# A change to a kernel

A Trainium2 kernel in raw Bass. Each change is traced through the code before it is run; then its result is given, and at the end why.

## The inputs

From the reference program:

~~~python
D_MODEL = 1024
BATCH = 1
SEQ = 512
DEPTH = 2
CHUNK = 64
HEAD_DIM = 64
N_HEADS = (D_MODEL // 2) // HEAD_DIM
N_KV_HEADS = N_HEADS // 4
Q_PER_KV = N_HEADS // N_KV_HEADS
ATTN_WIDTH = N_HEADS * HEAD_DIM
KV_WIDTH = N_KV_HEADS * HEAD_DIM
WINDOW = 128
WINDOW_CHUNKS = WINDOW // CHUNK
POOL_WINDOWS = (2, 4, 8, 16)
POOL_GROUPS = len(POOL_WINDOWS)
POOL_WIDTH = D_MODEL // 2
POOL_GROUP_DIM = POOL_WIDTH // POOL_GROUPS
D_FF = ((8 * D_MODEL // 3 + 255) // 256) * 256
IN_WIDTH = ATTN_WIDTH + 2 * KV_WIDTH + POOL_WIDTH + 2 * D_MODEL
ROPE_THETA = 10000.0
EPS = 1e-6
N_ADA = 9
kernel_name = "hybrid_swa_sink_pool_macaron_adaln"
_drawn_inputs = setup_inputs
def setup_inputs(seed: int = 0) -> dict:
    key = jax.random.key(seed)
    ks = jax.random.split(key, 20)
    f32 = jnp.float32
    def nrm(k, shape, scale):
        return jax.random.normal(k, shape, f32) * scale
    x = nrm(ks[0], (BATCH, SEQ, D_MODEL), 1.0)
    c = nrm(ks[1], (BATCH, D_MODEL), 1.0)
    start = jax.random.randint(ks[2], (BATCH, 1), 0, 64, dtype=jnp.int32) * CHUNK
    positions = start + jnp.arange(SEQ, dtype=jnp.int32)[None, :]
    return {
        "x": x,
        "c": c,
        "positions": positions,
        "w_ada": nrm(ks[3], (DEPTH, D_MODEL, N_ADA * D_MODEL), 0.5 * D_MODEL ** -0.5),
        "b_ada": nrm(ks[4], (DEPTH, N_ADA * D_MODEL), 0.02),
        "norm_g": 1.0 + nrm(ks[5], (DEPTH, 3, D_MODEL), 0.05),
        "w_ff1_up": nrm(ks[6], (DEPTH, D_MODEL, 2 * D_FF), D_MODEL ** -0.5),
        "w_ff1_down": nrm(ks[7], (DEPTH, D_FF, D_MODEL), D_FF ** -0.5),
        "w_in": nrm(ks[8], (DEPTH, D_MODEL, IN_WIDTH), D_MODEL ** -0.5),
        "q_norm_g": 1.0 + nrm(ks[9], (DEPTH, HEAD_DIM), 0.05),
        "k_norm_g": 1.0 + nrm(ks[10], (DEPTH, HEAD_DIM), 0.05),
        "sinks": nrm(ks[11], (DEPTH, N_HEADS), 0.5),
        "w_pool_grp": nrm(ks[12], (DEPTH, POOL_GROUPS, POOL_GROUP_DIM, POOL_GROUP_DIM), POOL_GROUP_DIM ** -0.5),
        "pool_scale": 1.0 + nrm(ks[13], (DEPTH, POOL_WIDTH), 0.1),
        "w_attn_o": nrm(ks[14], (DEPTH, ATTN_WIDTH, D_MODEL), ATTN_WIDTH ** -0.5),
        "w_pool_o": nrm(ks[15], (DEPTH, POOL_WIDTH, D_MODEL), POOL_WIDTH ** -0.5),
        "w_out": nrm(ks[16], (DEPTH, D_MODEL, D_MODEL), D_MODEL ** -0.5),
        "w_ff2_up": nrm(ks[17], (DEPTH, D_MODEL, 2 * D_FF), D_MODEL ** -0.5),
        "w_ff2_down": nrm(ks[18], (DEPTH, D_FF, D_MODEL), D_FF ** -0.5),
    }
def setup_inputs(seed=0):
    import zlib
    import numpy as np
    out = dict(_drawn_inputs(seed))
    spreads = {}
    factors = {'norm_g': 2.914, 'q_norm_g': 8.0, 'k_norm_g': 8.0, 'sinks': 8.0}
    for name, (base, spread) in spreads.items():
        noise = np.random.default_rng([zlib.crc32(name.encode()), seed]).standard_normal(out[name].shape)
        drawn = base * np.exp(spread * noise) if base else spread * noise
        out[name] = __import__('jax').numpy.asarray(drawn.astype(out[name].dtype))
    for name, factor in factors.items():
        out[name] = (out[name] * factor).astype(out[name].dtype)
    return out
~~~

## The kernel

This version passes the check below. Parts that the changes do not touch are left out, as marked.

~~~python
from contextlib import ExitStack
import numpy as np
import concourse.bass as bass
from concourse import mybir
F32 = mybir.dt.float32
F32R = mybir.dt.float32r
I32 = mybir.dt.int32
ALU = mybir.AluOpType
ACT = mybir.ActivationFunctionType
AX_X = mybir.AxisListType.X
P = 128
D = 1024
S = 512
DEPTH = 2
CHUNK = 64
N_CHUNKS = S // CHUNK
HEAD = 64
N_HEADS = 8
N_KV = 2
# ... lines 20 to 22 left out
D_FF = 2816
N_ADA = 9
EPS = 1e-6
ROPE_THETA = 10000.0
KT = D // P
JT = S // P
HALF_FT = D_FF // P // 2
ATTN_W = N_HEADS * HEAD
KV_W = N_KV * HEAD
POOL_W = D // 2
# ... lines 33 to 35 left out
STAGE_SLOTS, BANKS = 3, 5
STAGE_W = HALF_FT * 2 * P
HI_W = HALF_FT * P
AHEAD = 3
BLOCKS = 4
BLOCK_W = D // BLOCKS
# ... lines 42 to 45 left out
FF_TILES = 2 * HALF_FT + KT
# ... lines 47 to 50 left out
T_Y = T_GP + KT
T_OUT = T_Y + 2 * KT
MIX_TILES = T_OUT + KT
# ... lines 54 to 66 left out
FF_ADA = 3 * KT
ADA_PIECES = 3 * FF_ADA
FF_GROUPS = 3
ADA_GROUPS = 3 * FF_GROUPS
ADA_STEP = 3
SQ = 32
# ... lines 73 to 83 stand in the diff
ATT0 = T_P + 6
SOFT = 7 * N_CHUNKS
def soft_a(a):
    return 7 * a + 4
HALF = HEAD // 2
HEADS_W, HEADS_AT = 40, 8
K_ID, K_HEADS, K_FREQ, K_SIGN, K_CNT = 0, P, P + HEADS_W, P + HEADS_W + 1, P + HEADS_W + 2
# ... lines 91 to 97 left out
ROUND = 12582912.0
SIN_MAX = 3.1415925
# ... lines 100 to 112 left out
def trunk(nc, x, c, positions, w_ada, b_ada, norm_g, w_ff1_up, w_ff1_down, w_in, q_norm_g, k_norm_g,
          sinks, w_pool_grp, pool_scale, w_attn_o, w_pool_o, w_out, w_ff2_up, w_ff2_down, consts, out):
    ctx = ExitStack()
    with ctx:
        place = [nc.sbuf_base + (-nc.sbuf_base) % 64]
        def region(nbytes):
            at = place[0]
            place[0] += nbytes + (-nbytes) % 32
            return at
        def at(name, shape, dt, offset):
            return nc.alloc_sbuf_tensor_at(name, shape, dt, offset=offset)
        KB2 = S * 4
        r_stage = region(STAGE_SLOTS * STAGE_W * 4)
        r_hi = region(BANKS * HI_W * 4)
        r_x = region(KT * KB2)
        r_u = region(2 * KT * KB2)
        r_h = region(2 * HALF_FT * KB2)
        r_g = region(KT * KB2)
        r_e = region(4 * KB2)
        r_a = region(3 * (PAD + S) * 4)
        r_misc = region(7 * KB2)
# ... lines 134 to 139 left out
        x_rows = at("x_rows", [P, JT, D], F32, r_u)
        out_rows = at("out_rows", [P, JT, D], F32, r_u + KT * KB2)
        h_hi = at("h_hi", [P, HALF_FT, S], F32R, r_h)
        h_lo = at("h_lo", [P, HALF_FT, S], F32R, r_h + HALF_FT * KB2)
        LO = HALF_FT - KT
# ... lines 145 to 148 left out
        x_sq = [at(f"x_sq{i}", [P, D], F32, o) for i, o in enumerate((r_h + 5 * KT * BLOCK_W * 4, r_a))]
# ... lines 150 to 175 left out
        ada_stage = [at(f"ada_stage{i}", [P, D], F32, o) for i, o in enumerate((r_e, r_e + D * 4, r_a))]
        ada_acc = at("ada_acc", [P, D], F32, region(D * 4))
        ada_turned = at("ada_turned", [P, D // 2], F32, r_a + D * 4)
        ada_part = at("ada_part", [P, FF_GROUPS * ADA_SUMS], F32, region(FF_GROUPS * ADA_SUMS * 4))
        ada_quads = at("ada_quads", [SQ, 4, FF_GROUPS * ADA_SUMS], F32, region(4 * FF_GROUPS * ADA_SUMS * 4))
        block_rows = [at(f"block_rows{i}", [P, P], F32, r + 4 * KB2 + i * P * 4) for i in range(2)]
        consts_s = at("consts_s", [P, K_W], F32, region(K_W * 4))
        ones = at("ones", [P, 1], F32, region(32))
        rows = at("rows", [P, DEPTH, P], F32, r_g)
        c_rows = at("c_rows", [KT, P], F32, r_g + DEPTH * P * 4)
# ... lines 186 to 189 left out
        bias_t = at("bias_t", [P, START_TILES], F32, region(START_TILES * 4))
        x_ss = at("x_ss", [P, JT], F32, region(32))
        vec = at("vec", [P, DEPTH, N_ROWS], F32, region(DEPTH * N_ROWS * 4))
        lay = at("lay", [P, N_ROWS], F32, region(N_ROWS * 4))
        sink_all = at("sink_all", [P, DEPTH, 4], F32, region(DEPTH * 16))
        neg_sink = at("neg_sink", [P, 4], F32, region(32))
        c_act = at("c_act", [P, KT], F32, region(KT * 4))
        ada_sum = at("ada_sum", [P, N_ADA * KT], F32, region(N_ADA * KT * 4))
        shift_b = at("shift_b", [P, 3, 2, KT], F32, region(6 * KT * 4))
        gate_v = at("gate_v", [P, KT], F32, region(KT * 4))
        scale = at("scale", [P, 3, KT], F32, region(3 * KT * 4))
# ... lines 201 to 206 stand in the diff
        sink_d = at("sink_d", [P, 2, 4], F32, region(32))
        e_sum = at("e_sum", [P, 2, 4], F32, region(32))
        e_sink = at("e_sink", [P, 2, 4], F32, region(32))
        den = at("den", [P, 4], F32, region(32))
        inv_den = at("inv_den", [P, 4], F32, region(32))
        edge = at("edge", [P, PAD], F32, region(PAD * 4))
# ... lines 213 to 219 left out
        bank = [ctx.enter_context(nc.psum_tensor(f"bank{i}", [P, S], F32)) for i in range(BANKS)]
        ps5, ps6, ps7 = [ctx.enter_context(nc.psum_tensor(f"ps{i}", [P, S], F32)) for i in (5, 6, 7)]
        def out_bank(t):
            return (ps5, ps6, ps7, bank[2], bank[0], bank[1])[t % OUT_BANKS]
# ... lines 224 to 227 left out
        def sem(name):
            return ctx.enter_context(nc.semaphore(name))
# ... lines 230 to 248 left out
        silu_ready = sem("silu_ready")
        h_hi_ready = sem("h_hi_ready")
        h_lo_ready = sem("h_lo_ready")
        x_updated = sem("x_updated")
        squared = sem("squared")
# ... lines 254 to 259 stand in the diff
        u_lo_ready = sem("u_lo_ready")
        half_done = sem("half_done")
        gate_step = sem("gate_step")
        vec_step = sem("vec_step")
        ada_used = sem("ada_used")
        ada_summed = sem("ada_summed")
# ... lines 266 to 312 left out
        def tiles_before(l, i, half=0):
            return l * TILES + (0, 2 * FF_TILES, 2 * FF_TILES + MIX_TILES)[i] + half * FF_TILES
        def loads_before(l, i, half=0):
            per = (0, 2 * FF_LOADS, 2 * FF_LOADS + len(MIX_LOADS))
            return l * (LOADS // STAGE_SLOTS) + per[i] // STAGE_SLOTS + half * (FF_LOADS // STAGE_SLOTS)
        def x_before(l, i, half=0):
            return l * (2 * KT + 3 * HX) + (0, KT + HX, KT + 2 * HX)[i] + half * KT
        def event(l, i):
            return 3 * l + i
        def products_before(l, i, half):
            return l * 4 * HALF_FT + (0, 0, 2)[i] * HALF_FT + half * HALF_FT
        def pieces_before(l, i, half=0):
            return l * ADA_PIECES + (0, 2 * FF_ADA, 2 * FF_ADA)[i] + half * FF_ADA
        def turn_sets(l, i, half):
            if half:
                return [range(FF_GROUPS)] if i == 0 else []
            return [range(1), range(1, FF_GROUPS)] if i == 0 or l < DEPTH - 1 else [range(1)]
        def turns_before(l, i, half=0):
            return 5 * l + (0, 3, 3)[i] + 2 * half
        def ff_pieces(l, i, half):
            if i == 0:
                return FF_ADA
            return (FF_ADA if l < DEPTH - 1 else KT) * (1 - half)
        def groups_before(l, i, half=0):
# ... lines 337 to 343 stand in the diff
        def ff_load_of(n):
            return n // 2, n % 2
        MIX_LOAD_OF = {t + j: (i, j) for i, (t, k) in enumerate(MIX_LOADS) for j in range(k)}
        def depth(kind, n):
            if kind == "ff":
                return KT if n < 2 * HALF_FT or n >= FF_TILES else HALF_FT
            return QPK if T_Y <= n < T_OUT else KT
# ... lines 351 to 378 left out
        N_LATE = 16 * (2 * DEPTH + 1)
        block = ctx.enter_context(nc.Block())
        @block.sync
        def _(sp):
            def ff_half(l, i, half, up, down):
# ... lines 384 to 386 left out
                for n in range(FF_LOADS):
# ... lines 388 to 397 left out
                    elif n < HALF_FT:
                        up_load(up_v, l, half, n)
                    else:
                        m = 2 * (n - HALF_FT)
                        sp.dma_start(dst[:, :, :], down_v[l, :, half * HALF_FT:(half + 1) * HALF_FT, m * P:(m + 2) * P]
# ... lines 403 to 409 left out
            def up_load(up_v, l, half, n):
                s = n % STAGE_SLOTS
                dst = stage[s][:, :].rearrange("p (k c) -> p k c", c=2 * P)
                at = (half * HALF_FT + n) * P
# ... lines 414 to 416 left out
            def unit_load(u):
                src = w_ada.rearrange("l (k p) n -> l p k n", p=P)
                for i, (v, b) in enumerate(unit_blocks(u)):
                    sp.dma_start(ada_block[unit_at(u) + i][:, :, :],
                                 src[0, :, :, v * D + b * BLOCK_W:v * D + (b + 1) * BLOCK_W]).then_inc(unit_in[u], 16)
# ... lines 422 to 425 left out
            def ada_piece(l, i, half, a):
                g, k = divmod(a, KT)
# ... lines 428 to 434 left out
                sp.dma_start(ada_stage[a % ADA_SLOTS][:, :], src[l + (i > 0 and g > 0), k, :, v * D:(v + 1) * D]
                             ).then_inc(ada_in[a % ADA_SLOTS], 16)
            def mix(l):
# ... lines 438 to 441 left out
                for n, (t, k) in enumerate(MIX_LOADS):
# ... lines 443 to 446 left out
                    else:
                        last = sum(MIX_LOADS[n - STAGE_SLOTS]) - 1
# ... lines 449 to 457 left out
                    elif t == T_K:
# ... lines 459 to 465 left out
                    elif t < T_Y:
                        col = P_OFF + (t - T_P) * P
                        sp.dma_start(dst[:, :, 0:k * P], in_v[l, :, :, col:col + k * P]).then_inc(loaded[s], LOADED)
                    elif t < T_OUT:
# ... lines 470 to 475 left out
                    else:
                        sp.dma_start(dst[:, :, :], out_v[l, :, :, (t - T_OUT) * P:(t - T_OUT + 2) * P]
# ... lines 478 to 492 left out
            for l in range(DEPTH):
# ... lines 494 to 498 left out
            for t in range(2 * JT):
                h, j = divmod(t, JT)
                sp.wait_ge((turned_kept, turned_kept_act)[t % 2], t // 2 + 1)
                half = slice(h * D // 2, (h + 1) * D // 2)
# ... lines 503 to 505 left out
        def _(pool):
# ... lines 507 to 511 left out
            def window_sums(l, g):
# ... lines 513 to 516 left out
                for i in range(g + 1):
# ... lines 518 to 521 left out
                    nc.gpsimd.tensor_tensor(pool_s[i % 2][:, PAD:], src[:, PAD:], src[:, PAD - step:PAD + S - step],
                                            ALU.add).then_inc(pool_step, 1)
                    src = pool_s[i % 2]
            nc.gpsimd.memset(ones[:, :], 1.0).then_inc(pads_zeroed, 1)
# ... lines 526 to 529 left out
            for i in range(DEPTH):
# ... lines 531 to 533 left out
            for row, src in ((C_QG, q_norm_g), (C_KG, k_norm_g)):
                for i in range(DEPTH):
# ... lines 536 to 539 left out
            for l in range(DEPTH):
# ... lines 541 to 552 left out
                for half in range(2):
                    for n in range(FF_TILES - AHEAD * (l == DEPTH - 1 and half == 1)):
                        low_part("ff", tiles_before(l, 2, half), n + AHEAD)
        @block.scalar
        def _(act):
# ... lines 558 to 563 left out
            def square(e, step):
                m, frames = ((step, slice(0, S)) if step < KT - 2
                             else (KT - 2 + (step - KT) % 2, slice(0, FH) if step < KT else slice(FH, S)))
                act.wait_ge(x_updated, x_before(*divmod(e, 3)) - HX + step + 1)
                added = {KT - 1: KT - 2, KT: KT - 3, KT + 1: KT - 1}.get(step, step - 1)
                if added > 0:
# ... lines 570 to 584 stand in the diff
            def ff_half(l, i, half):
                tiles, loads = tiles_before(l, i, half), loads_before(l, i, half)
                for n in range(FF_TILES):
                    if tiles + n + AHEAD == START_TILES + 1:
                        act.wait_ge(bias_summed, 1)
                    if START_TILES < tiles + n + AHEAD < DEPTH * TILES:
                        round_weights("ff", tiles, loads, n + AHEAD)
                    if n < 2 * HALF_FT and n % 2 == 0:
# ... lines 593 to 599 left out
                            bias = bias_t[:, n:n + 1]
                        nc.scalar.activation(silu[:, j % 2, :], bank[n % BANKS][:, :], ACT.Silu, bias=bias
                                             ).then_inc(silu_ready, 1)
                    if l + i + half == 0 and n == 2:
                        positions_load()
                    if l + i + half == 0 and n == 15:
# ... lines 606 to 611 stand in the diff
                act.wait_ge(u_lo_ready, U_STEPS)
                act.dma_start(pos_i[:, :], positions[0].partition_broadcast(P)).then_inc(late_in, 16)
                with nc.allow_non_contiguous_dma(reason="eight sinks"):
                    for i in range(DEPTH):
                        for t in range(2):
                            act.dma_start(sink_all[t * CHUNK:(t + 1) * CHUNK, i, :],
                                          sinks[i].rearrange("(b t) -> t b", t=2)[t].partition_broadcast(CHUNK)
                                          ).then_inc(late_in, 16)
            def attend(l, a):
# ... lines 621 to 623 left out
                if a < N_CHUNKS:
                    keys = slice(0, CHUNK) if a == 0 else slice(0, 2 * CHUNK)
                    act.wait_ge(soft_step, l * SOFT + soft_a(a))
                    for b in range(4):
                        nc.scalar.activation(probs[a % 2][:, b, keys], ps5[:, b * P:(b + 1) * P][:, keys], ACT.Exp,
                                             scale=nw_y[:, 4 * a + b:4 * a + b + 1], bias=neg_max[:, a % 2, b:b + 1],
                                             accum_out=e_sum[:, a % 2, b:b + 1]).then_inc(exp_ready, 1)
                    nc.scalar.activation(e_sink[:, a % 2, :], sink_d[:, a % 2, :], ACT.Exp).then_inc(exp_ready, 1)
            def mix(l):
                tiles, loads = tiles_before(l, 1), loads_before(l, 1)
                for n in range(MIX_TILES):
# ... lines 635 to 649 left out
                    if T_P + 2 <= n <= T_P + 5:
                        g = n - T_P - 2
                        act.wait_ge(pool_grouped, l * 4 + g + 1)
                        nc.scalar.activation(h_hi[:, 4 + g, :], ps5[:, :], ACT.Copy, scale=lay[:, C_POOL + g:C_POOL + g + 1]
# ... lines 654 to 663 left out
                        if 3 <= g < KT:
                            act.wait_ge(k_ready, 2 * (l + 1))
                        nc.scalar.activation(dst, bank[n % BANKS][:, :], ACT.Tanh, scale=0.5
                                             ).then_inc(gate_read, 1)
                    if ATT0 <= n < ATT0 + N_CHUNKS + 2:
# ... lines 669 to 674 stand in the diff
            act.dma_start(c_rows[:, :], c.rearrange("b (r c) -> (b r) c", c=P)).then_inc(c_in, 16)
            act.wait_ge(pads_zeroed, 1)
            nc.scalar.activation(x_ss[:, 0:1], ones[:, :], ACT.Silu).then_inc(table_ready, 1)
            for j in range(JT):
                act.wait_ge(x_in[j], 16)
# ... lines 680 to 685 left out
                if j == 1:
                    act.wait_ge(c_turned, 1)
                    nc.scalar.activation(c_act[:, :], ps5[:, 0:KT], ACT.Silu).then_inc(act_step, 1)
# ... lines 689 to 721 left out
            for l in range(DEPTH):
# ... lines 723 to 731 left out
            for t in range(1, 2 * JT, 2):
                h, j = divmod(t, JT)
                act.wait_ge(turned, KT + t + 1)
                nc.scalar.activation(out_rows[:, j, h * D // 2:(h + 1) * D // 2], out_bank(t)[:, :], ACT.Copy
                                     ).then_inc(turned_kept_act, 1)
        @block.vector
        def _(dve):
            def rsqrt_step(count, src, columns, over, step):
                v, y, t = nw_v[:, columns], nw_y[:, columns], nw_t[:, columns]
                if step:
                    dve.wait_ge(newton, count + step)
                if step == 0:
                    ins = nc.vector.tensor_scalar(v, src, 1.0 / over, EPS, ALU.mult, ALU.add)
                elif step == 1:
                    ins = nc.vector.tensor_scalar(y.bitcast(I32), v.bitcast(I32), 1, None, ALU.logical_shift_right)
                elif step == 2:
                    ins = nc.vector.tensor_scalar(y.bitcast(I32), y.bitcast(I32), -1.0, float(0x5F3759DF),
                                                  ALU.mult, ALU.add)
                elif step % 3 == 0:
                    ins = nc.vector.tensor_tensor(t, y, y, ALU.mult)
                elif step % 3 == 1:
                    ins = nc.vector.scalar_tensor_tensor(t, t, -0.5, v, ALU.mult, ALU.mult)
                else:
                    ins = nc.vector.scalar_tensor_tensor(y, t, 1.5, y, ALU.add, ALU.mult)
                ins.then_inc(newton, 1)
# ... lines 757 to 760 left out
            def vectors(l, i):
# ... lines 762 to 766 left out
                nc.vector.tensor_tensor(both, ada_sum[:, first:first + 2 * KT], lay[:, C_ADA + first:C_ADA + first + 2 * KT],
                                        ALU.add).then_inc(vec_step, 1)
                dve.wait_ge(vec_step, count + 1)
                nc.vector.scalar_tensor_tensor(scale[:, i, :], shift_b[:, i, 1, :], 1.0,
                                               lay[:, C_NORM + i * KT:C_NORM + (i + 1) * KT], ALU.add, ALU.mult
                                               ).then_inc(vec_step, 1)
            def make_gate(l, i, half):
                at = 3 * i * KT
                count = 6 * l + 2 * i
                dve.wait_ge(ada_added, turns_before(l, i) + (1, 0, 1)[i])
                nc.vector.tensor_tensor(gate_v[:, :], ada_sum[:, at:at + KT], lay[:, C_ADA + at:C_ADA + at + KT], ALU.add
                                        ).then_inc(gate_step, 1)
                dve.wait_ge(gate_step, count + 1)
                nc.vector.tensor_scalar(gate[:, i, :], gate_v[:, :], 0.5, None, ALU.mult).then_inc(gate_step, 1)
                dve.wait_ge(gate_step, count + 2)
# ... lines 782 to 790 stand in the diff
                def scaled(q):
                    h, k = divmod(q, KT)
                    if k == 0:
                        dve.wait_ge(rstd_spread, (l * 3 + i) * 2 + h + 1)
                    if q >= XS_SLOTS:
                        dve.wait_ge(u_lo_ready, base + q - XS_SLOTS + 1)
                    frames = slice(h * FH, (h + 1) * FH)
                    nc.vector.scalar_tensor_tensor(xs[:, q % XS_SLOTS, :], x_t[:, k, frames], scale[:, i, k:k + 1],
                                                   (ps6, ps7)[h][:, frames], ALU.mult, ALU.mult).then_inc(xs_ready, 1)
                def low(q):
                    h, k = divmod(q, KT)
                    part = u_hi[:, k, h * FH:(h + 1) * FH]
                    dve.wait_ge(u_hi_ready, base + q + 1)
                    nc.vector.scalar_tensor_tensor(u_lo[:, k, h * FH:(h + 1) * FH], xs[:, q % XS_SLOTS, :],
                                                   shift_b[:, i, 0, k:k + 1], part, ALU.add, ALU.subtract
                                                   ).then_inc(u_lo_ready, 1)
                dve.wait_ge(vec_step, vec_before(l, i) + 2)
                for q in range(U_STEPS):
                    scaled(q)
                    if q:
                        low(q - 1)
# ... lines 812 to 819 stand in the diff
                nc.vector.scalar_tensor_tensor(x_t[:, m, frames], product[:, frames], gate[:, i, m:m + 1],
                                               x_t[:, m, frames], ALU.mult, ALU.add).then_inc(x_updated, 1)
            def update_x(l, i, half, m, n, tiles):
                dve.wait_ge(tile_done, tiles + n + DONE)
                update(i, m, bank[n % BANKS], slice(0, S))
                if half == (i != 1) and m >= 2 and event(l, i) + 1 < 3 * DEPTH:
                    add_squares(event(l, i) + 1, m - 1)
            def add_squares(e, step):
                m = KT - 2 if step >= KT - 2 else step
                frames = slice(0, S) if step < KT - 2 else slice(0, FH) if step == KT - 2 else slice(FH, S)
# ... lines 830 to 833 left out
                nc.vector.tensor_tensor(sq_sum[:, frames], sq_sum[:, frames], squares[:, frames], ALU.add
                                        ).then_inc(squares_added, 1)
            def close_first(l, i):
                e, last = event(l, i) + 1, event(l, i) + 1 == 3 * DEPTH
                for j in range(2):
                    dve.wait_ge(half_done, 6 * l + 2 * i + j + 1)
                    update(i, KT - 2 + j, bank[j], slice(0, FH))
                    if not last:
                        add_squares(e, KT - 3 + j)
            def close_second(l, i, j, done):
                dve.wait_ge(tile_done, done + j)
                update(i, KT - 2 + j, bank[BANKS - 2 + j], slice(FH, S))
            def to_next(l, i, done):
                stats(*divmod(event(l, i) + 1, 3), 0)
                close_second(l, i, 0, done)
                add_squares(event(l, i) + 1, KT - 1)
                normalise(*divmod(event(l, i) + 1, 3), lambda: close_second(l, i, 1, done))
            def ada_piece(l, i, half, a):
# ... lines 852 to 854 left out
                if k == 0:
                    nc.vector.tensor_scalar(ada_acc[:, :], ada_stage[a % ADA_SLOTS][:, :], c_k, None, ALU.mult
                                            ).then_inc(ada_used, 1)
                else:
                    dve.wait_ge(ada_used, count)
                    nc.vector.scalar_tensor_tensor(ada_acc[:, :], ada_stage[a % ADA_SLOTS][:, :], c_k, ada_acc[:, :],
                                                   ALU.mult, ALU.add).then_inc(ada_used, 1)
            def sum_group(l, i, half, g, first):
                dve.wait_ge(ada_used, pieces_before(l, i, half) + (g + 1) * KT)
                for q in range(2):
# ... lines 865 to 867 left out
                    nc.vector.transpose(ada_turned[:, :], ada_acc[:, q * D // 2:(q + 1) * D // 2]).then_inc(ada_summed, 1)
                    dve.wait_ge(ada_summed, done + 1)
                    at = (g - first) * ADA_SUMS + q * ADA_SUMS // 2
                    nc.vector.tensor_reduce(ada_part[:, at:at + ADA_SUMS // 2],
                                            ada_turned[:, :].rearrange("p (j r) -> p j r", r=SQ), AX_X, ALU.add
                                            ).then_inc(ada_summed, 1)
            def add_quarters(l, i, half, t, groups):
                n, count = len(groups) * ADA_SUMS, turns_before(l, i, half) + t
                dve.wait_ge(ada_summed, 4 * (groups_before(l, i, half) + groups[-1] + 1))
                for b in range(4):
                    ins = nc.vector.tensor_copy(ada_quads[:, b, 0:n], ada_part[b * SQ:(b + 1) * SQ, 0:n])
                ins.then_inc(ada_kept, 1)
# ... lines 880 to 882 left out
                for q in range(4):
                    ins = nc.vector.tensor_reduce(ada_sum[q * SQ:(q + 1) * SQ, at:at + len(groups) * KT], quads[:, q, :, :],
                                                  AX_X, ALU.add)
                ins.then_inc(ada_added, 1)
            def ff_half(l, i, half):
                tiles = tiles_before(l, i, half)
                count = products_before(l, i, half)
                for n in range(FF_TILES):
                    if n < 2 * HALF_FT and n % 2 == 1:
# ... lines 892 to 896 left out
                        if l + i + half == 0 and n < START_TILES:
                            if j == 0:
                                dve.wait_ge(bias_ready, 1)
                            ins = nc.vector.scalar_tensor_tensor(prod[:, j % 2, :], bank[n % BANKS][:, :], bias_t[:, n:n + 1],
                                                                 silu[:, j % 2, :], ALU.add, ALU.mult)
                        else:
                            ins = nc.vector.tensor_tensor(prod[:, j % 2, :], silu[:, j % 2, :], bank[n % BANKS][:, :], ALU.mult)
                        ins.then_inc(product_ready, 1)
# ... lines 905 to 909 left out
                    if n >= 2 * HALF_FT and (half == 0 or n < FF_TILES - 2):
                        update_x(l, i, half, n - 2 * HALF_FT, n, tiles)
                    elif n == FF_TILES - 2:
# ... lines 913 to 930 left out
            def rotate(l, t):
# ... lines 932 to 937 left out
                nc.vector.scalar_tensor_tensor(rope_a[:, :], src[:, :], lay[:, g:g + 1], cos_t[:, :], ALU.mult, ALU.mult
                                               ).then_inc(rope_step, 1)
                for h in range(2):
                    to, other = slice(h * HEAD, (h + 1) * HEAD), slice((1 - h) * HEAD, (2 - h) * HEAD)
                    ins = nc.vector.scalar_tensor_tensor(rope_b[to, :], src[other, :], lay[other, g:g + 1], sin_t[other, :],
                                                         ALU.mult, ALU.mult)
                ins.then_inc(rope_step, 1)
                dve.wait_ge(rope_step, count + 2)
                if t == T_K:
                    nc.vector.tensor_tensor(k_sum[:, :], rope_a[:, :], rope_b[:, :], ALU.add).then_inc(rope_step, 1)
                else:
                    v = "p (c q) -> p c q"
                    nc.vector.tensor_tensor(q_rot[:, :, t, :], rope_a[:, :].rearrange(v, q=CHUNK),
                                            rope_b[:, :].rearrange(v, q=CHUNK), ALU.add).then_inc(rope_step, 1)
            def qk_factors(l):
# ... lines 953 to 957 left out
                for h in range(2):
                    r = slice(h * HEAD, (h + 1) * HEAD)
                    nc.vector.tensor_scalar(v_q[r, :, :, :], turned_sums[r, :, :, 4 * h:4 * h + 4], HEAD * EPS, None, ALU.add)
                    ins = nc.vector.tensor_scalar(v_k[r, :, :], turned_sums[r, h, :, 8:12:2], 1.0 / HEAD, EPS, ALU.mult, ALU.add)
                ins.then_inc(newton, 1)
                for step in range(1, NEWTON):
                    rsqrt_step(count, None, slice(0, 40), HEAD, step)
                dve.wait_ge(newton, count + NEWTON)
                y_k = nw_y[:, 4 * N_CHUNKS:].rearrange("p (j g) -> p j g", g=N_KV).unsqueeze(3)
                wide = rstd_b[:, :].rearrange("p (j h g c) -> p h j g c", h=2, g=N_KV, c=HALF)
                for h in range(2):
                    ins = nc.vector.tensor_copy(wide[:, h, :, :, :], y_k.to_broadcast([P, JT, N_KV, HALF]))
                ins.then_inc(k_widened, 1)
# ... lines 971 to 976 left out
            def pool_mix(l, g):
                dve.wait_ge(pool_step, l * 10 + (g + 1) * (g + 2) // 2)
                s, own, count = pool_s[g % 2], pool_in[g % 2], (l * 4 + g) * 3
                nc.vector.tensor_tensor(edge[:, :], s[:, PAD:2 * PAD], consts_s[:, K_CNT + g * PAD:K_CNT + (g + 1) * PAD],
                                        ALU.mult).then_inc(pool_mixed, 1)
                nc.vector.scalar_tensor_tensor(own[:, 2 * PAD:], s[:, 2 * PAD:], 1.0 / POOL_WINDOWS[g],
                                               own[:, 2 * PAD:], ALU.mult, ALU.subtract).then_inc(pool_mixed, 1)
# ... lines 984 to 986 left out
            def pool_out(l, g):
                dve.wait_ge(pool_hi, l * 4 + g + 1)
                nc.vector.scalar_tensor_tensor(h_lo[:, LO + 4 + g, :], ps5[:, :], lay[:, C_POOL + g:C_POOL + g + 1],
                                               h_hi[:, 4 + g, :], ALU.mult, ALU.subtract).then_inc(pool_lo, 1)
            def attend(l, a):
# ... lines 992 to 994 left out
                if a < N_CHUNKS:
# ... lines 996 to 1001 left out
                    nc.vector.tensor_tensor(row_max[:, :], row_max[:, :], nw_y[:, 4 * a:4 * a + 4], ALU.mult).then_inc(soft_step, 1)
                    dve.wait_ge(soft_step, at_a - 2)
                    nc.vector.scalar_tensor_tensor(neg_max[:, a % 2, :], row_max[:, :], -1.0, neg_sink[:, :],
                                                   ALU.mult, ALU.min).then_inc(soft_step, 1)
# ... lines 1006 to 1020 left out
                if a < N_CHUNKS:
# ... lines 1022 to 1025 left out
                    nc.vector.reciprocal(inv_den[:, :], den[:, :]).then_inc(soft_step, 1)
# ... lines 1027 to 1031 left out
            def merged(l, n, tiles):
# ... lines 1033 to 1035 left out
                if which == 0:
# ... lines 1037 to 1040 left out
                    nc.vector.scalar_tensor_tensor(merge[:, 0, :], gate_a[:, m, :], 1.0, bank[n % BANKS][:, :],
                                                   ALU.add, ALU.mult).then_inc(mix_read, 1)
                    return
                nc.vector.scalar_tensor_tensor(merge[:, 1, :], gate_p[m][:, :], 1.0, bank[n % BANKS][:, :],
                                               ALU.add, ALU.mult).then_inc(mix_read, 1)
                dve.wait_ge(mix_read, l * READS + 1 + (n - T_Y) + 1)
                nc.vector.tensor_tensor(merge[:, 0, :], merge[:, 0, :], merge[:, 1, :], ALU.add).then_inc(merge_step, 2)
# ... lines 1048 to 1052 left out
            def mix(l):
                tiles = tiles_before(l, 1)
                dve.wait_ge(lo_ready, tiles + AHEAD)
                for n in range(MIX_TILES):
# ... lines 1057 to 1062 left out
                    if n == 0:
                        nc.vector.tensor_scalar(neg_sink[:, :], sink_all[:, l, :], -1.0, None, ALU.mult).then_inc(sink_ready, 1)
# ... lines 1065 to 1068 left out
                    if n == T_V:
                        read_tile(tiles, n, v_t[:, :])
                        dve.wait_ge(qk_summed, (l + 1) * 5)
                        nc.vector.tensor_copy(qk_rows[:, :], ps5[:, 0:P]).then_inc(qk_kept, 1)
# ... lines 1073 to 1089 left out
            def angle_step(step):
                dve.wait_ge(setup_step, DEPTH + step)
                if step == 0:
                    dve.wait_ge(late_in, N_LATE)
                    ins = nc.vector.tensor_copy(angle[:, :], pos_i[:, :])
                elif step == 1:
                    ins = nc.vector.tensor_scalar(angle[:, :], angle[:, :], consts_s[:, K_FREQ:K_FREQ + 1], None, ALU.mult)
                elif step == 2:
                    ins = nc.vector.tensor_scalar(turns[:, :], angle[:, :], float(1.0 / (2 * np.pi)), ROUND, ALU.mult, ALU.add)
                elif step == 3:
                    ins = nc.vector.tensor_scalar(turns[:, :], turns[:, :], ROUND, None, ALU.subtract)
                elif step < 7:
                    ins = nc.vector.scalar_tensor_tensor(angle[:, :], turns[:, :], -(TWO_PI_1, TWO_PI_2, TWO_PI_3)[step - 4],
                                                         angle[:, :], ALU.mult, ALU.add)
                else:
                    ins = nc.vector.tensor_scalar(angle[:, :], angle[:, :], SIN_MAX, -SIN_MAX, ALU.min, ALU.max)
                ins.then_inc(setup_step, 1)
            def unit_vectors(u):
# ... lines 1108 to 1113 left out
                if u == BLOCKS:
                    summed = ps5[:, 0:P].rearrange("p (k r) -> p k r", r=SQ)[:, :, 0]
                    nc.vector.tensor_tensor(shift_b[:, 0, 0, 0:PLAIN], summed, bias[:, 0, 0:PLAIN], ALU.add).then_inc(first_vec, 1)
                    return
                k = slice(2 * u, 2 * u + 2)
                if u < 2:
                    nc.vector.tensor_tensor(shift_b[:, 0, 1, k], ps5[:, 0:2], bias[:, 1, k], ALU.add).then_inc(first_vec, 1)
                else:
                    summed = ps5[:, 0:P].rearrange("p (v k r) -> p v k r", v=2, r=SQ)[:, :, :, 0]
                    nc.vector.tensor_tensor(shift_b[:, 0, :, k], summed, bias[:, :, k], ALU.add).then_inc(first_vec, 1)
                dve.wait_ge(first_vec, 2 * u + 1)
                nc.vector.scalar_tensor_tensor(scale[:, 0, k], shift_b[:, 0, 1, k], 1.0, lay[:, C_NORM + 2 * u:C_NORM + 2 * u + 2],
                                               ALU.add, ALU.mult).then_inc(first_vec, 1)
            def unit_xs(u):
                dve.wait_ge(first_vec, 2 * u + 2)
                for k in (2 * u, 2 * u + 1):
# ... lines 1130 to 1133 left out
                    nc.vector.scalar_tensor_tensor(x_full(k)[:, :], x_t[:, k, :], scale[:, 0, k:k + 1], ps6[:, :],
                                                   ALU.mult, ALU.mult).then_inc(xs_ready, 2)
# ... lines 1136 to 1138 left out
            def first_low(k):
                dve.wait_ge(u_hi_ready, 2 * ((k - PLAIN) % KT) + 2)
                nc.vector.scalar_tensor_tensor(u_lo[:, k, :], x_full(k)[:, :], shift_b[:, 0, 0, k:k + 1], u_hi[:, k, :],
                                               ALU.add, ALU.subtract).then_inc(u_lo_ready, 2)
            def bias_column():
                dve.wait_ge(bias_turned, 1)
                nc.vector.tensor_copy(bias_t[:, :], ps5[:, 0:P].rearrange("p (n r) -> p n r", r=SQ)[:, :, 0]).then_inc(bias_ready, 1)
# ... lines 1146 to 1156 left out
            dve.wait_ge(setup_step, DEPTH)
# ... lines 1158 to 1181 left out
            def angles_done():
# ... lines 1183 to 1185 left out
                nc.vector.tensor_tensor(cos_t[:, :], cos_t[:, :], cos_t[:, :], ALU.mult).then_inc(setup_step, 1)
                dve.wait_ge(setup_step, DEPTH + 10)
                nc.vector.tensor_scalar(cos_t[:, :], cos_t[:, :], -2.0, 1.0, ALU.mult, ALU.add).then_inc(setup_step, 1)
# ... lines 1189 to 1212 left out
        def _(pe):
# ... lines 1214 to 1266 left out
            def norm_spread(l, i, h):
                pe.wait_ge(newton, newton_before(norm_call(l, i, h) + 1))
# ... lines 1269 to 1301 left out
            def ff_half(l, i, half):
# ... lines 1303 to 1305 left out
                def one(n):
# ... lines 1307 to 1311 left out
                    else:
                        pe.wait_ge(x_updated, x_count + n - BANKS - 2 * HALF_FT + 1)
# ... lines 1314 to 1317 left out
                    else:
                        tile("ff", base, n, *h_parts(),
                             before=(lambda k: pe.wait_ge(h_lo_ready, count + k + 1)) if n == 2 * HALF_FT else None)
# ... lines 1321 to 1354 left out
            def group_pool(l, g):
# ... lines 1356 to 1360 left out
                mm(ps5[:, :], pool_w[:, g, :], pool_in[g % 2][:, PAD:], start=True, stop=True).then_inc(pool_grouped, 1)
# ... lines 1362 to 1389 left out
            def mix(l):
                base, x_count = tiles_before(l, 1), x_before(l, 1)
                for n in range(FIRST, MIX_TILES - 2):
# ... lines 1393 to 1405 left out
                    else:
                        pe.wait_ge(x_updated, x_count + o - T_OUT + 1)
# ... lines 1408 to 1506 left out
            def bias_turn():
                pe.wait_ge(bias_kept, 1)
                nc.tensor.transpose(ps5[:, 0:P], block_rows[1][:, :], ident).then_inc(bias_turned, 1)
            pe.sem_inc(tile_done, BANKS)
            pe.wait_ge(c_in, 32)
            nc.tensor.transpose(ps5[:, 0:KT], c_rows[:, :], ident[0:KT, 0:KT]).then_inc(c_turned, 1)
# ... lines 1513 to 1523 left out
            pe.wait_ge(setup_step, DEPTH)
            pe.wait_ge(newton, newton_before(2))
# ... lines 1526 to 1550 left out
            def turn_out(p):
                for t in {1: range(0, 4), 2: range(4, 6), 3: range(6, 8)}[p]:
                    h, j = divmod(t, JT)
                    if t in (0, 4, 6):
                        pe.wait_ge(x_updated, x_before(DEPTH, 0) - {0: 4, 4: 2, 6: 0}[t])
# ... lines 1556 to 1585 left out
~~~

## The check

Each version is built for the chip and then run in the instruction-level simulator with its race detector on. The run must end, and the outputs must be finite and agree with the reference within bounds. A version can fail by a data race, a semaphore race, a deadlock, NaN or inf, wrong values, a read of memory that it has not written, or a refusal by the build. The simulator fills memory that was never written with NaN and refuses most reads of bytes that still belong to an earlier tile.

## Change 1, to the kernel above

~~~diff
--- before.py
+++ after.py
@@ -73,11 +73,12 @@
 ADA_SUMS = D // SQ
 SUM_STEPS = {ADA_STEP + (g + 1) * KT - 1: g for g in range(FF_GROUPS)}
 NEWTON = 12
+ROOT = 5
 VEC_STEPS = 1 + 3 * 2
 FH = S // 2
 HX = KT + 2
 XS_SLOTS = 8
-SUM_K, SPREAD_K, SUM_B_K, SPREAD_B_K = 4, 4, 1, 5
+SUM_K, SPREAD_K, SUM_B_K, SPREAD_B_K = 5, 4, 2, 5
 U_STEPS = 2 * KT
 FIRST = AHEAD
 OUT_BANKS = 6
@@ -201,6 +202,8 @@
         gate = at("gate", [P, 3, KT], F32, region(3 * KT * 4))
         nw_v = at("nw_v", [P, 40], F32, region(160))
         nw_y = at("nw_y", [P, 40], F32, region(160))
+        nw_s = at("nw_s", [P, 4], F32, region(32))
+        root_junk = at("root_junk", [P, 1], F32, region(32))
         nw_t = at("nw_t", [P, 40], F32, region(160))
         neg_max = at("neg_max", [P, 2, 4], F32, region(32))
         row_max = at("row_max", [P, 4], F32, region(32))
@@ -254,6 +257,8 @@
         squares_added = sem("squares_added")
         norm_summed = sem("norm_summed")
         newton = sem("newton")
+        rooted = sem("rooted")
+        root_table = sem("root_table")
         rstd_spread = sem("rstd_spread")
         xs_ready = sem("xs_ready")
         u_hi_ready = sem("u_hi_ready")
@@ -337,7 +342,9 @@
             return l * ADA_GROUPS + (0, 2 * FF_GROUPS, 2 * FF_GROUPS)[i] + half * FF_GROUPS
         CALLS = 7
         def newton_before(call):
-            return max(call - 1, 0) * NEWTON
+            if call < 2:
+                return 0
+            return NEWTON + sum(NEWTON if c % CALLS == 4 else ROOT for c in range(2, call))
         def norm_call(l, i, h):
             return CALLS * l + (0, 2, 5)[i] + h
         DONE = BANKS + 1
@@ -570,15 +577,26 @@
                     act.wait_ge(squares_added, (KT - 1) * (e - 1) + added)
                 nc.scalar.activation((squares if m else sq_sum)[:, frames], x_t[:, m, frames], ACT.Square
                                      ).then_inc(squared, 1)
+            def root_ready(e):
+                if e > 1:
+                    act.wait_ge(root_table, e - 1)
+                nc.scalar.activation(root_junk[:, :], ones[:, :], ACT.Sqrt).then_inc(root_table, 1)
+            def root(l, i, h):
+                e, c = event(l, i), slice(2 * h, 2 * h + 2)
+                act.wait_ge(newton, newton_before(norm_call(l, i, h)) + 1)
+                nc.scalar.activation(nw_s[:, c], nw_v[:, c], ACT.Sqrt).then_inc(rooted, 1)
             def square_tile(e, m):
                 square(e, m)
                 if m == KT - 1:
                     square(e, KT)
             def round_u(l, i):
+                root(l, i, 0)
                 for q in range(U_STEPS):
                     h, k = divmod(q, KT)
                     if q == 3:
                         square(event(l, i), KT + 1)
+                    if q == 5:
+                        root(l, i, 1)
                     act.wait_ge(xs_ready, (l * 3 + i) * U_STEPS + q + 1)
                     nc.scalar.activation(u_hi[:, k, h * FH:(h + 1) * FH], xs[:, q % XS_SLOTS, :], ACT.Identity,
                                          bias=shift_b[:, i, 0, k:k + 1]).then_inc(u_hi_ready, 1)
@@ -606,6 +624,8 @@
                         act.wait_ge(setup_step, DEPTH + 8)
                         nc.scalar.activation(sin_t[:, :], angle[:, :], ACT.Sin).then_inc(act_step, 1)
                         nc.scalar.activation(cos_t[:, :], angle[:, :], ACT.Sin, scale=0.5).then_inc(act_step, 1)
+                    if n == 2 * HALF_FT + 1 and half == 1 and event(l, i) + 1 < 3 * DEPTH:
+                        root_ready(event(l, i) + 1)
                     if n >= 2 * HALF_FT and half == 1 and event(l, i) + 1 < 3 * DEPTH:
                         square_tile(event(l, i) + 1, n - 2 * HALF_FT)
             def positions_load():
@@ -669,6 +689,8 @@
                         attend(l, n - ATT0)
                     if T_P <= n < T_Y:
                         round_weights("mix", tiles, loads, n + AHEAD)
+                    if n == T_OUT + 1:
+                        root_ready(event(l, 1) + 1)
                     if n >= T_OUT:
                         square_tile(event(l, 1) + 1, n - T_OUT)
             act.dma_start(consts_s[:, :], consts).then_inc(c_in, 16)
@@ -782,9 +804,25 @@
             def stats_step(l, i, h, step):
                 if step == 0:
                     dve.wait_ge(norm_summed, 2 * (event(l, i) - 1) + h + 1)
-                rsqrt_step(newton_before(norm_call(l, i, h)), ps5[:, 2 * h:2 * h + 2], slice(2 * h, 2 * h + 2), D, step)
+                c = slice(2 * h, 2 * h + 2)
+                v, y, t = nw_v[:, c], nw_y[:, c], nw_t[:, c]
+                if step == 1:
+                    dve.wait_ge(rooted, 2 * (event(l, i) - 1) + h + 1)
+                elif step:
+                    dve.wait_ge(newton, newton_before(norm_call(l, i, h)) + step)
+                if step == 0:
+                    ins = nc.vector.tensor_scalar(v, ps5[:, c], 1.0 / D, EPS, ALU.mult, ALU.add)
+                elif step == 1:
+                    ins = nc.vector.reciprocal(y, nw_s[:, c])
+                elif step == 2:
+                    ins = nc.vector.tensor_tensor(t, y, y, ALU.mult)
+                elif step == 3:
+                    ins = nc.vector.scalar_tensor_tensor(t, t, -0.5, v, ALU.mult, ALU.mult)
+                else:
+                    ins = nc.vector.scalar_tensor_tensor(y, t, 1.5, y, ALU.add, ALU.mult)
+                ins.then_inc(newton, 1)
             def stats(l, i, h):
-                for step in range(NEWTON):
+                for step in range(ROOT):
                     stats_step(l, i, h, step)
             def normalise(l, i, last_update=None):
                 base = (l * 3 + i) * U_STEPS
@@ -812,8 +850,8 @@
                     if last_update:
                         if q == 2:
                             last_update()
-                        if 4 <= q < 4 + NEWTON // 3:
-                            for step in range(3 * (q - 4), 3 * (q - 4) + 3):
+                        if 4 <= q < 7:
+                            for step in ((0,), (1, 2), (3, 4))[q - 4]:
                                 stats_step(l, i, 1, step)
                 low(U_STEPS - 1)
             def update(i, m, product, frames):
~~~

### Trace

1. Hunks in order.
 - Constants: adds `ROOT = 5`; `SUM_K` goes from 4 to 5 and `SUM_B_K` from 1 to 2.
 - Buffers: adds `nw_s` [P,4] and `root_junk` [P,1] in SBUF, 32 bytes per partition each.
 - Semaphores: adds `rooted` and `root_table`.
 - `newton_before`: now sums 12 or 5 per call.
 - Scalar engine: adds `root_ready` (a dummy Sqrt) and `root` (Sqrt of `nw_v` into `nw_s`). `round_u` calls `root(l, i, 0)` at its start and `root(l, i, 1)` at q == 5.
 - Scalar `ff_half` and `mix`: call `root_ready` at the second closing tile.
 - Vector `stats_step`: five steps, where step 1 waits on `rooted` and takes a reciprocal of `nw_s`; `stats` runs `range(ROOT)`.
 - `normalise`: places steps 0, then 1-2, then 3-4 at q = 4, 5, 6.

2. Counts of `newton`. `newton_before(2)` = 12, as it was. `newton_before(3)` = 17 and `newton_before(4)` = 22. Call 4 (c % 7 == 4) is `qk_factors`, which still makes 12 increments, so `newton_before(5)` = 34. Calls 5 and 6 add 5 each, giving 44 before call 7. Call 11 is the second layer's `qk_factors`. `norm_call(0,1,0)` = 2 and `norm_call(0,2,0)` = 5 agree with this. The arithmetic matches the increments.

3. Operands and space. Sqrt reads SBUF fp32 and writes SBUF fp32. The reciprocal reads `nw_s[:, c]`, which `root` writes with the same columns. `root_junk` is never read. The growth is 64 bytes per partition. `ones` is filled by a memset that increments `pads_zeroed`, and the scalar engine waits on that before its first use. These operands are legal and written before they are read.

4. Is `nw_v` or `nw_s` raced? `root` waits for `newton_before + 1`, which is step 0's increment. Step 1 waits for `rooted` at 2*(e-1)+h+1, so event 1 needs 1 and then 2. A later `root` overwrites `nw_s` only after a later call's step 0, and by then `newton` includes the older reciprocal's increment. A later step 0 overwrites `nw_v` after the older step 1 saw `rooted`. Both directions are ordered by those waits.

5. Does the new wait on `rooted` close a cycle for h = 0? The vector side for the first handover, event 1 (l = 0, i = 1), runs in `to_next`:
 - `stats(*divmod(event(l, i) + 1, 3), 0)` comes first, with all five steps.
 - `close_second(l, i, 0, done)` comes after it.

 Step 1 of that `stats` is `dve.wait_ge(rooted, 1)`.

6. Who makes `rooted` 1? Only `root(0, 1, 0)`, the first line of scalar `round_u(0, 1)`. Before that, scalar `ff_half(0, 0, 1)` runs its last trip, n = FF_TILES - 1, which calls `square_tile(1, 7)`. That is `square(1, 7)` followed at once by `square(1, 8)`, since m == KT - 1.

7. What `square(1, 8)` needs: `act.wait_ge(x_updated, x_before(0, 1) - HX + 8 + 1)`. With KT = 8 and HX = 10, `x_before(0,1)` = 18, so the wait is for 17. `square(1, 7)` waits for 16.

8. How far `x_updated` gets before `to_next`. The half-0 section makes 8 updates. In half 1, `update_x` runs for closing tiles 0 to 5, `n < FF_TILES - 2`, which makes 6, for a total of 14. `close_first` makes 2 (the first frames of tiles 6 and 7), for a total of 16. The 17th is `close_second(..., 0, ...)`, the second frames of tile 6. That agrees with the scalar side: step 8 has m = KT - 2 + 0 = 6 and frames `slice(FH, S)`, the very bytes `close_second` writes.

9. The cycle is then:
 - the vector engine at step 1 of `stats` waits for `rooted` 1;
 - the scalar engine waits in `square(1, 8)` for `x_updated` 17;
 - update 17 stands behind step 1 on the vector queue;
 - `root(0, 1, 0)` stands behind `square(1, 8)` on the scalar queue.

 The Trainium skill's page on PSUM says the ScalarE and VectorE queues are strict FIFO, so neither can be overtaken.

10. Could hidden code place `round_u` earlier on the scalar queue? The caller of `round_u` is left out. `root(0,1,0)` needs `newton` 13, which is step 0, which needs `norm_summed` 1. That sum covers the first frames of tiles 6 and 7. Tile 7's square is step 7, printed inside `square_tile(e, KT - 1)` with step 8 straight after it. `round_u` also holds step 9 (`KT + 1`) of the same squares. So no call site can fall between step 7 and step 8, and one before step 7 would block on a sum that lacks its square. The old version had no such cycle, because its twelve steps waited only on `norm_summed` and `newton`.

11. Could the moved `SUM_K` or any tensor-engine order release it? The tensor engine increments neither `rooted` nor `x_updated`; both incrementing lines are printed, in `root` and `update`. Nothing else reaches 17.

12. The h = 1 half: `root(l, i, 1)` at q == 5 needs step 0, which the vector engine issues at q == 4 after `low(3)`. `low(3)` needs the scalar engine's q = 3. The 18th update is made at q == 2, before the scalar engine's `square(e, KT + 1)` at q == 3. The vector engine's step 1 at q == 5 follows `low(4)`, which needs the scalar engine's q = 4, before `root`. This half would proceed; the exact slots of the sums on the tensor engine are in left-out lines.

13. Weighing: the h = 0 cycle is met at the first handover, on every schedule, before any output is written. No printed line opens it. The counts, buffers and the h = 1 half appear sound. The forecast is a deadlock between the vector engine's wait on `rooted` and the scalar engine's wait on `x_updated` at 17.

Verdict before the run: it deadlocks (chance of passing: 3 in 100).

### Result

The version deadlocked.

~~~text
DeadlockException: Deadlock detected!
simulate(): machine quiescent with 49 timeline(s) still parked — deadlock:
  core 0 I-1077: parked on SemWait { wait: SyncWait { sync_type: semaphore, id: 126, ant_name: Some("hi_ready"), wait_mode: sem_ge_imm, wait_value: Some(64), wait_reg: None }, receive_overhead_ns: 35 }
  core 0 I-1827: parked on SemWait { wait: SyncWait { sync_type: semaphore, id: 133, ant_name: Some("x_updated"), wait_mode: sem_ge_imm, wait_value: Some(17), wait_reg: None }, receive_overhead_ns: 4 }
  core 0 I-364: parked on SemWait { wait: SyncWait { sync_type: semaphore, id: 128, ant_name: Some("tile_done"), wait_mode: sem_ge_imm, wait_value: Some(65), wait_reg: None }, receive_overhead_ns: 0 }
  core 0 I-4033: parked on SemWait { wait: SyncWait { sync_type: semaphore, id: 138, ant_name: Some("rooted"), wait_mode: sem_ge_imm, wait_value: Some(1), wait_reg: None }, receive_overhead_ns: 7 }
[cut]
~~~

## Trying a fix

Step 9 found this cycle: the message parks one wait on `rooted` at 1 and one on `x_updated` at 17. A repair can free `root(0, 1, 0)` from update 17; issuing it between squares 7 and 8 leaves the vector order alone.

~~~diff
--- before.py
+++ after.py
@@ -589,7 +589,7 @@
                 square(e, m)
                 if m == KT - 1:
+                    root(*divmod(e, 3), 0)
                     square(e, KT)
             def round_u(l, i):
-                root(l, i, 0)
                 for q in range(U_STEPS):
                     h, k = divmod(q, KT)
~~~

Step 0 needs the first-frame sum, whose last square is step 7, now ahead of `root` on the scalar queue. `root` then releases step 1, the vector engine reaches update 17, and `square(e, KT)` follows. Every event keeps one root per half, so the counts stand. The risk is in the left-out tensor lines: if `SUM_K` 5 and `SPREAD_K` 4 lie in one tile, a second deadlock was hidden. Different tiles are likelier. Chance of passing: 85 in 100.

The patched version passed the check.

The run confirms that the printed cycle was the only obstacle in the simulator; the patched version was not run on a chip. The patch cures the fault and, where the handover runs in `to_next`, adds no order that was not there: `square(e, KT)` already had to wait for an update issued after all of `stats`. The vector lines that close `mix` are left out. The remark on `SUM_K` and `SPREAD_K` guessed at left-out lines; the pass excludes a deadlock there. Moving `close_second` before step 1 in `to_next` is another place, untried.

## Why change 1 failed

The deciding rule comes from the code's issue order plus the Trainium skill's page on PSUM: the ScalarE and VectorE queues are strict FIFO, so a wait holds back all that stands behind it on its queue. The starting kernel had no scalar step inside `stats`; its whole chain ran on the vector engine. A chip would hang too (not run).

The trace in hindsight. The forecast was right, and steps 5 to 9 decided it. Step 10 worked around the left-out caller of `round_u`, and steps 5 and 8 took `close_first` to run before `to_next`, though their callers are left out; the parked waits bear this out. Step 12 left the slots of the tensor engine's sums open. The patched version keeps `root(l, i, 1)` at q == 5 and passed, so in the simulator that half runs through; the failing version stopped before it.

To carry over. When a step of a chain on one engine is moved to a second in-order engine, list what stands before the new instruction on that queue and check that none of it waits, directly or through another engine, for work that stands behind the first engine's wait for the moved step.
